# A change to a kernel

A Trainium2 kernel in raw Bass. Each change is traced through the code before it is run; then its result is given, and at the end why.

## The inputs

From the reference program:

~~~python
D_MODEL = 1024
BATCH = 1
SEQ = 512
DEPTH = 1
EPS = 1e-6
NEG_INF = -1e30
FORCE_SCORE = 1e4
N_BRANCH = 3
GMLP_WIDTH = 1024
GMLP_GROUPS = 4
GMLP_GROUP_DIM = GMLP_WIDTH // GMLP_GROUPS
GMLP_CHUNK = 128
NSA_HEADS = 16
NSA_KV_GROUPS = 4
NSA_HEAD_DIM = 64
NSA_HPG = NSA_HEADS // NSA_KV_GROUPS
NSA_Q_WIDTH = NSA_HEADS * NSA_HEAD_DIM
NSA_KV_WIDTH = NSA_KV_GROUPS * NSA_HEAD_DIM
CMP_BLOCK = 32
CMP_STRIDE = 16
CMP_HIDDEN = 256
SEL_BLOCK = 64
SEL_TOP_N = 16
WINDOW = 512
NSA_Q_CHUNK = 64
RNN_WIDTH = 1024
RNN_HEADS = 16
RNN_HEAD_DIM = RNN_WIDTH // RNN_HEADS
CONV_WIDTH = 4
LRU_C = 8.0
D_FF = -(-8 * D_MODEL // (3 * 256)) * 256
IN_SPLITS = (GMLP_WIDTH, GMLP_WIDTH, NSA_Q_WIDTH, 6 * NSA_KV_WIDTH, N_BRANCH * NSA_HEADS, RNN_WIDTH, RNN_WIDTH, N_BRANCH * D_MODEL)
D_IN = sum(IN_SPLITS)
DEPTH_2 = 2
HEAD_DIM = 64
N_HEADS_A = 8
N_HEADS_B = 8
N_KV_HEADS_B = 2
DILATED_BRANCHES = ((128, 1), (512, 4), (2048, 16))
WINDOW_B = 128
REL_BUCKETS = 32
RWKV_HEAD = 64
def setup_inputs(seed=0):
    out = dict(first_inputs(seed))
    for name, value in second_inputs(seed + 1).items():
        if name != "x":
            out[name + "_2"] = value
    return out
def setup_inputs(seed=0):
    import zlib
    import numpy as np
    out = dict(_drawn_inputs(seed))
    spreads = {}
    factors = {'gmlp_ln_b': 2.707,
     'nsa_pe_k': 8.0,
     'rnn_ba': 4.947,
     'rnn_bx': 3.595,
     'attn_sink_2': 8.0,
     'rk_gn_w_2': 2.744,
     'rk_gn_b_2': 6.57,
     'rk_w1_2': 6.127,
     'rk_w2_2': 5.954}
    for name, (base, spread) in spreads.items():
        noise = np.random.default_rng([zlib.crc32(name.encode()), seed]).standard_normal(out[name].shape)
        drawn = base * np.exp(spread * noise) if base else spread * noise
        out[name] = __import__('jax').numpy.asarray(drawn.astype(out[name].dtype))
    for name, factor in factors.items():
        out[name] = (out[name] * factor).astype(out[name].dtype)
    return out
~~~

## The kernel

This version passes the check below. Parts that the changes do not touch are left out, as marked.

~~~python
import math
import numpy as np
import concourse.bass as bass
from concourse import mybir
F32 = mybir.dt.float32
F32R = mybir.dt.float32r
BF16 = mybir.dt.bfloat16
ALU = mybir.AluOpType
ACT = mybir.ActivationFunctionType
AX = mybir.AxisListType
P = 128
S = 512
D = 1024
NB = D // P
QT = S // P
PIECE = 2048
UNIT = 1024
# ... lines 18 to 25 left out
NMLP = MLP // P
HMLP = NMLP // 2
# ... lines 28 to 37 left out
NSA_WIDE = 1280
# ... lines 39 to 53 left out
PIECES, PIECE0, SPLIT, SPLIT0 = [], {}, [], {}
# ... lines 55 to 57 left out
        SPLIT0[_name] = len(SPLIT)
# ... lines 59 to 72 left out
def before_in_ring(s):
    s -= 3
    while s >= 0 and not ringed(s):
        s -= 3
# ... lines 77 to 83 stand in the diff
        self.nc, self.sems, self.counts, self.values = nc, {}, {}, {}
        self.counting = True
# ... lines 86 to 91 left out
    def at(self, *event):
        if self.counting:
            return self.values.get(event)
        return self.values[event]
class Lane:
    def __init__(self, name, e, signals):
        self.name, self.e, self.signals, self.met, self.newest = name, e, signals, {}, None
    def wait_ge(self, mark):
        if mark is None or self.signals.counting:
            return
        sem, value = mark
        if self.met.get(sem.name, 0) < value:
            self.met[sem.name] = value
            self.e.wait_ge(sem, value)
    def up(self, name, *events, by=1):
        s = self.signals
        s.counts[name] = s.counts.get(name, 0) + by
        self.newest = (s.semaphore(name), s.counts[name])
        for event in events:
            s.values[event] = self.newest
        return self.newest[0], by
    def mark(self, *event):
        self.signals.values[event] = self.newest
# ... lines 115 to 122 left out
def memory(nc, I, out):
    g = Core()
    g.I, g.out, g.sig = I, out, Signals(nc)
    g.at = g.sig.at
    base = -(-nc.sbuf_base // 64) * 64
    g.psum = [nc.alloc_psum_tensor(f"bank{i}", [P, 512], F32) for i in range(4)]
    g.psum_pair = nc.alloc_psum_tensor("banks4_5", [P, 1024], F32)[:, :]
    g.psum += [g.psum_pair[:, 0:512], g.psum_pair[:, 512:1024]]
    g.psum += [nc.alloc_psum_tensor(f"bank{i}", [P, 512], F32) for i in range(6, 8)]
    g.bank_of, g.bank_last, g.turn, g.rotating = {}, {}, 0, ROT
    def area(name, at, n, dtype=F32):
        assert at + n <= (nc.sbuf_usable_end - base) // 4, (name, at, n)
        return nc.alloc_sbuf_tensor_at(name, [P, n], dtype, offset=base + 4 * at)[:, :]
# ... lines 136 to 143 left out
        t.name, t.weights, t.last, t.kt, t.nx, t.next = name, weights, weights[-1], kt, next_norm, next_weights
        t.out, t.gain, t.next_gain, t.parts, t.turned = out, gains[:, 0:D], gains[:, D:2 * D], parts, turned
        t.junk, t.stage = junk, stage
        return t
    class Shelf:
        def __init__(self, name, at, size):
            self.ap, self.top, self.size = area(name, at, size), 0, size
        def take(self, n):
            a = self.ap[:, self.top:self.top + n]
            self.top += n
            assert self.top <= self.size, (self.top, self.size)
            return a
        def take3(self, a, b):
            return three(self.take(a * b), b)
# ... lines 158 to 161 left out
    W0 = SLOT0 + 6 * UNIT
# ... lines 163 to 167 left out
    g.vec, at = {}, 0
    for name, n in VECS:
        g.vec[name] = g.vec_t[:, at:at + n]
        at += n
    g.ident, g.tri, g.bd, g.bdm = (k.take(P) for _ in range(4))
    g.eps = k.take(4)
    g.st = k.take3(QT, 8)
# ... lines 175 to 189 left out
    L.st = three(a.take(QT * 4), 4)
    L.uT = a.take3(NB, S)
    L.pre = Core()
    L.pre.nx, L.pre.out, L.pre.next_gain, L.pre.parts, L.pre.turned = "pre_mix", by_tokens(L.yB), L.yC[:, 0:2, :].rearrange(
        "p a b -> p (a b)"), L.hs, None
# ... lines 195 to 205 left out
    own = a.take(3 * NSA_WIDE)
# ... lines 207 to 279 left out
    for layer in range(2):
        M = Core()
        g.M.append(M)
        at = W0 + layer * 2 * NB * S
# ... lines 284 to 288 left out
    R = Core()
    g.R = R
    a = Shelf("rwkv", W0, 3 * NB * S + 4 * S)
    R.kv = a.take(2 * NB * S).rearrange("p (a b s) -> p a b s", a=2, s=S)
    R.rT = a.take3(NB, S)
    R.kT, R.vT = R.kv[:, 0], R.kv[:, 1]
    R.hT = R.vT
    R.lw, R.la = a.take(S), a.take(S)
    R.tg = a.take3(2, S)
# ... lines 298 to 307 stand in the diff
    R.LK = a.take(2048).rearrange("p (a u t) -> p a u t", a=2, t=CH)
    R.X = a.take3(2 * NCH, CH)
    lows = [area(f"scan_low{j}", SLOT0 + 3 * UNIT + (SPLIT0["w_ro"] + j) % 3 * UNIT, UNIT) for j in range(3)]
    R.Y, R.XT = three(lows[0], CH), [three(q, CH) for q in lows[1:]]
    a = Shelf("scan_head", W3 + 2 * NB * S, 2 * NB * S)
    R.eye, R.centre = a.take(CH), a.take(CH)
    R.rm = a.take(S)
    R.wd = [a.take3(2, P) for _ in range(2)]
    R.halves = a.take(48)
    R.w0h, R.a0h, R.ka2, R.omka = R.halves[:, 0:16], R.halves[:, 16:32], R.halves[:, 32:40], R.halves[:, 40:48]
    R.kkh = a.take(8)
    R.kk = a.take(S)
    R.sg, R.ta, R.kd = (a.take3(2, S) for _ in range(3))
    R.e1 = a.take(1056)
    ed = [R.e1[:, 522 * d:522 * d + 522] for d in range(2)]
    R.e0 = three(R.e1[:, 0:1044], 522)[:, :, 1:521].rearrange("p d (c t) -> p d c t", t=65)[:, :, :, 0:CH]
    R.e1s = [three(ed[0][:, 2:522], 65)[:, :, 0:CH], three(ed[1][:, 0:520], 65)[:, :, 0:CH]]
    R.wcs = [a.take3(2, NCH) for _ in range(3)]
    R.BB, R.KB = (a.take3(2, S) for _ in range(2))
    a = Shelf("scan_b", W3, 2 * NB * S)
    R.LM = [a.take3(2 * NCH, CH) for _ in range(2)]
    R.G1, R.TBK = [a.take3(2 * NCH, CH) for _ in range(2)], [a.take3(4 * NCH, CH) for _ in range(2)]
    R.TB, R.TK = [q[:, 0:2 * NCH] for q in R.TBK], [q[:, 2 * NCH:4 * NCH] for q in R.TBK]
    a = Shelf("scan_c", W3 + 4 * NB * S, END - W3 - 4 * NB * S)
    R.wg = [a.take3(2, P) for _ in range(2)]
    R.lm = a.take(2 * 6 * CH).rearrange("p (d l a) -> p d l a", d=2, l=6)
    R.mM = a.take(4 * CH).rearrange("p (d a t) -> p d a t", d=2, a=2)
    assert 48 <= a.top - 16 * CH and a.top <= 48 + 3 * S
    R.TV = [a.take3(NCH, CH) for _ in range(2)]
    R.U, R.SA, R.Sb, R.Sw = (a.take3(2, CH) for _ in range(4))
    R.oS, R.sq = a.take3(2, S), a.take(S)
    R.ys = pair("rwkv_y", W0, NB * S)
    heads_at = W3 + 2 * NB * S
    R.apart = {"ro_unit0": pair("ro_unit0", heads_at + 1208 + S, UNIT), "ro_unit2": pair("ro_unit2", W3 + 4 * UNIT, UNIT),
               "ro_unit3": pair("ro_unit3", W3, UNIT)}
    R.sqs = [R.sq, R.KB[:, 1, :]]
    late_rates = area("last_gate", W0 + 3 * NB * S, 2 * S)
    R.gates = {NB - 2: R.kd, NB - 1: three(late_rates, S)}
# ... lines 346 to 353 left out
    R.t = outcome("rwkv_out", ("w_ro",), NB, "mlp1", "w_m110", rwkv_out, rwkv_gains, g.M[1].hs, stage="rwkv_out")
# ... lines 355 to 359 left out
def bank(g, pe, key, i=None):
    if i is None:
        i = g.turn % g.rotating
        g.turn += 1
    if i in g.bank_last:
        pe.wait_ge(g.at("drained", g.bank_last[i]))
    g.bank_last[i] = key
    g.bank_of[key] = i
    return g.psum[i]
# ... lines 369 to 371 left out
def fence(g, lane, phase):
    for other in ("pe", "act", "dve", "pool"):
        lane.wait_ge(g.at("end", phase, other))
# ... lines 375 to 393 left out
def act_unit(g, act, s):
    piece, raw = raw_unit(g, s)
    act.wait_ge(g.at("landed", piece))
    if s in ENTRY:
        for event in entry_free(s):
            act.wait_ge(g.at(*event))
    elif before_in_ring(s) >= 0:
        act.wait_ge(g.at("unit_read", before_in_ring(s)))
    act.e.activation(halves(g, s)[0], raw, ACT.Copy).then_inc(*act.up("act_unit_high", ("high", s)))
def low_unit(g, lane, s):
    piece, raw = raw_unit(g, s)
    hi, lo = halves(g, s)
    lane.wait_ge(g.at("high", s))
    lane.e.tensor_tensor(lo, raw, hi.bitcast(F32), ALU.subtract).then_inc(*lane.up(f"{lane.name}_unit_low", ("low", s)))
# ... lines 408 to 435 left out
        ps = bank(g, pe, key)
# ... lines 437 to 458 left out
def pe_token_gemm(g, pe, name, sets, part, ready):
    for n in range(sets):
        banks = [bank(g, pe, (name, (n, qt))) for qt in range(QT)]
        for k in range(NB):
# ... lines 463 to 477 left out
            if k % 2 == 1:
                pe.mark("unit_read", s)
# ... lines 480 to 485 stand in the diff
        if f % 2 and s < GROUP_END[GROUP_OF[name]]:
# ... lines 487 to 537 left out
def pe_half_block(g, pe, t, nb, half):
    key, s, at = (t.next, nb), SPLIT0[t.next] + nb, 2 * P * half
    ps = g.psum[g.bank_of[key]] if half else bank(g, pe, key)
    pe.wait_ge(g.at("high", s))
    pe.wait_ge(g.at("low", s))
    for k in range(NB):
        hi, lo = (w[:, k * P:(k + 1) * P] for w in halves(g, s))
        xh, xl = (x[:, at:at + 2 * P] for x in cols(t.parts, k))
        for q in (2 * half, 2 * half + 1):
            pe.wait_ge(g.at("part_high", (t.nx, q, k // 4)))
            pe.wait_ge(g.at("part_low", (t.nx, q, k // 4)))
# ... lines 549 to 564 left out
def pe_out_gemm(g, pe, name, kt, part, ready, t=None):
    for n in range(2):
        banks = [bank(g, pe, (name, (n, q))) for q in range(QT)]
        late = LATE if t and n else 0
        for k, q in [(k, q) for k in range(kt - late) for q in range(QT)] + [(k, q) for q in range(QT) for k in range(kt - late, kt)]:
# ... lines 570 to 587 left out
            if f % 2 and q == QT - 1:
                pe.mark("unit_read", s)
    if t and t.nx:
        for q in (2, 3):
            pe_turn(g, pe, t, q)
def pe_turn(g, pe, t, q):
    for c in range(2):
# ... lines 595 to 601 stand in the diff
        act.wait_ge(g.at("gathered", t.name, n, q))
        if q >= 2 or n:
# ... lines 604 to 607 left out
    act.e.activation(dst, src, ACT.Square, accum_out=g.st[:, q, n:n + 1]).then_inc(*act.up("act_norm", ("squared", t.name, n, q)))
def act_out_root(g, act, t, q):
    act.wait_ge(g.at("squared", t.name, 1, q))
    act.wait_ge(g.at("first_mean", t.name, q))
    act.e.activation(g.st[:, q, 3:4], g.st[:, q, 1:2], ACT.Sqrt, scale=1.0 / D, bias=g.st[:, q, 2:3]).then_inc(
        *act.up("act_norm", ("root", t.name, q)))
def act_pre_root(g, act, t, q):
    act.e.activation(t.out[:, q, :], g.x[:, q, :], ACT.Square, accum_out=g.st[:, q, 5:6]).then_inc(*act.up("act_norm"))
    act.wait_ge(act.newest)
    act.e.activation(g.st[:, q, 6:7], g.st[:, q, 5:6], ACT.Sqrt, scale=1.0 / D, bias=g.eps[:, 0:1]).then_inc(
        *act.up("act_norm", ("root", t.nx, q)))
def turned_block(g, lane, t, q, c):
    return filled(g, lane, ("turned", t.nx, q, c))[:, :].rearrange("p (j t) -> p j t", t=P)
def turned_part(t, part, q, c):
# ... lines 622 to 635 stand in the diff
def turned_events(nx, k):
    return [(part, (nx, q, k // 4)) for q in range(QT) for part in ("part_high", "part_low")]
def act_seam(g, act, t, steps):
    for what, i in steps:
        if what == "unit":
            act_unit(g, act, i)
        else:
            act_out_square(g, act, t, *i)
    act.e.activation(g.st[:, 0, 3:4], g.eps[:, 0:1], ACT.Sqrt).then_inc(*act.up("act_norm"))
    act.wait_ge(act.newest)
    for q in range(QT):
# ... lines 647 to 650 left out
        act.wait_ge(g.at("stream_new", t.name, q))
# ... lines 652 to 655 left out
def act_out(g, act, t):
    for what, i in out_steps(t.last, t.kt, True):
        if what == "unit":
            act_unit(g, act, i)
        else:
            act_out_square(g, act, t, *i)
    units = list(first_units(t.next)) if t.next else []
    for q in range(QT):
        act_out_square(g, act, t, 1, q)
        act_out_root(g, act, t, q)
        if not t.nx:
# ... lines 667 to 679 stand in the diff
    dve.wait_ge(g.at("first_part", t.name, n, q))
    dve.e.tensor_tensor(out, out, ps[:, :], ALU.add).then_inc(
# ... lines 682 to 689 left out
def dve_first_mean(g, dve, t, q):
    dve.wait_ge(g.at("squared", t.name, 0, q))
    dve.e.tensor_scalar(g.st[:, q, 2:3], g.st[:, q, 0:1], 1.0 / D, EPS, ALU.mult, ALU.add).then_inc(
        *dve.up("dve_norm", ("first_mean", t.name, q)))
def dve_stream(g, dve, t, q):
    dve.wait_ge(g.at("root", t.name, q))
    dve.e.reciprocal(g.st[:, q, 4:5], g.st[:, q, 3:4]).then_inc(*dve.up("dve_norm"))
# ... lines 697 to 700 left out
    dve.e.scalar_tensor_tensor(x, t.out[:, q, :], g.st[:, q, 4:5], x, ALU.mult, ALU.add).then_inc(
        *dve.up("dve_stream", ("stream_new", t.name, q)))
def dve_normed(g, dve, t, q):
# ... lines 704 to 709 stand in the diff
    for what, i in steps:
        if what == "unit":
            low_unit(g, dve, i)
# ... lines 713 to 729 left out
def dve_out(g, dve, t):
# ... lines 731 to 739 left out
    units = list(first_units(t.next)) if t.next else []
    for q in range(QT):
        if t.junk:
            dve_out_sum(g, dve, t, 1, q)
        if t.nx and q:
# ... lines 745 to 762 stand in the diff
    pool.wait_ge(g.at("gains", t.name))
# ... lines 764 to 767 left out
def first_part_copies(g, lane, t):
    for what, i in out_steps(t.weights[0], t.kt, False):
        if what == "unit":
            act_unit(g, lane, i) if lane.name == "act" else low_unit(g, lane, i)
        elif turns(i[1]) == lane.name:
            key = (t.weights[0], i)
            drain_copy(g, lane, key, t.out[:, i[1], half_of(i[0])], filled(g, lane, key)[:, :], ("first_part", t.name, *i))
# ... lines 775 to 782 left out
def drain_copy(g, lane, key, dst, src, *events, last=True):
    events = events + ((("drained", key),) if last else ())
    if lane.name == "act":
        return lane.e.activation(dst, src, ACT.Copy).then_inc(*lane.up("act_drained", *events))
    return lane.e.tensor_copy(dst, src).then_inc(*lane.up("dve_drained", *events))
# ... lines 788 to 791 left out
def pe_front(g, pe):
# ... lines 793 to 800 left out
    for fb in range(NB):
        ps = bank(g, pe, ("mixed", fb))
# ... lines 803 to 806 left out
        m.then_inc(*pe.up("pe_mixed", ("filled", ("mixed", fb))))
    end(g, pe, "front")
def act_front(g, act):
# ... lines 810 to 812 left out
    units = first_units("w_v")
# ... lines 814 to 828 left out
        half, qt = i
# ... lines 830 to 832 left out
    for what, i in gemm_steps("w_u", NB, range(NB)):
# ... lines 834 to 838 left out
        if i < QT:
            act.wait_ge(g.at("centred", i))
            act.wait_ge(act.newest)
            act.e.activation(L.sqs, L.V[:, i, :], ACT.Square, accum_out=L.st[:, i, 1:2]).then_inc(*act.up("act_ln"))
        if i == QT - 1:
            act.wait_ge(act.newest)
            act.e.activation(L.st[:, :, 2], L.st[:, :, 1], ACT.Sqrt, scale=1.0 / D, bias=g.eps[:, 0:1]).then_inc(
                *act.up("act_ln", ("deviations",)))
    end(g, act, "front")
def dve_front(g, dve):
    L, st = g.L1, g.L1.st
    dve.wait_ge(g.at("first_gain"))
    units = first_units("w_v")
# ... lines 852 to 866 left out
        for qt in range(QT):
# ... lines 868 to 870 left out
    dve.e.tensor_tensor(st[:, :, 0], sums[:, 0], sums[:, 1], ALU.add).then_inc(*dve.up("dve_ln"))
    dve.wait_ge(dve.newest)
    dve.e.tensor_scalar(st[:, :, 0], st[:, :, 0], 1.0 / D, None, ALU.mult).then_inc(*dve.up("dve_ln"))
    dve.wait_ge(dve.newest)
    for qt in range(QT):
        dve.e.tensor_scalar(L.V[:, qt, :], L.V[:, qt, :], st[:, qt, 0:1], None, ALU.subtract).then_inc(
            *dve.up("dve_ln", ("centred", qt)))
    for what, i in gemm_steps("w_u", NB, range(NB)):
# ... lines 879 to 881 left out
        if i == QT - 1:
            dve.wait_ge(g.at("deviations"))
            dve.e.reciprocal(st[:, :, 3], st[:, :, 2]).then_inc(*dve.up("dve_ln"))
            dve.wait_ge(dve.newest)
        if i >= QT:
            qt = i - QT
            dve.e.scalar_tensor_tensor(L.V[:, qt, :], L.V[:, qt, :], st[:, qt, 3:4], L.lng, ALU.mult, ALU.mult).then_inc(
# ... lines 889 to 891 left out
    for fb in range(NB):
        dve.wait_ge(g.at("u", fb))
        ps = filled(g, dve, ("mixed", fb))
        dve.e.tensor_tensor(L.yA[:, fb, :].rearrange("p (n t) -> p n t", t=P), ps[:, :].rearrange("p (n t) -> p n t", t=P),
                            L.bsB[:, fb // 2, :].unsqueeze(1).broadcast_to((P, QT, P)), ALU.add).then_inc(
            *dve.up("dve_drained", ("drained", ("mixed", fb))))
# ... lines 898 to 900 left out
def pool_front(g, pool):
    L, I = g.L1, g.I
    pool.e.memset(g.eps[:, 0:1], EPS).then_inc(*pool.up("pool_set"))
    pool.e.memset(g.eps[:, 1:2], GN_EPS).then_inc(*pool.up("pool_set", ("eps",)))
    pool.e.dma_start(L.pre.next_gain, I["gains"][0, :].partition_broadcast(P)).then_inc(*pool.up("first_gain_landed", ("first_gain",), by=16))
    pool.e.dma_start(g.ident, I["ident"][:, :]).then_inc(*pool.up("ident_landed", ("ident",), by=16))
    pool.wait_ge(g.at("landed", 0))
    for dst, src in ((g.vec_t, I["vecs"][:, :]), (g.tri, I["tri"][:, :]), (g.bd, I["bd"][:, :])):
        pool.e.dma_start(dst, src).then_inc(*pool.up("consts_landed", ("consts",), by=16))
    for dst, src in ((L.lng, I["ln_g"][0, :].partition_broadcast(P)), (L.lnb, I["ln_b"][0, :].partition_broadcast(P)),
                     (L.wsT, I["wsT"].rearrange("p (a b) -> p a b", b=P)),
                     (L.bsB, I["bs"][0, :].partition_broadcast(P).rearrange("p (a b) -> p a b", b=P))):
        pool.e.dma_start(dst, src).then_inc(*pool.up("ln_landed", ("ln_consts",), by=16))
# ... lines 914 to 921 left out
    ps = bank(g, pe, "gates")
# ... lines 923 to 932 left out
    ps = bank(g, pe, "gates_t")
    pe.wait_ge(g.at("drained", "gates"))
    for qt in range(QT):
# ... lines 936 to 951 left out
def act_nsa_in(g, act):
# ... lines 953 to 964 left out
    for what, i in gemm_steps("w_kv", NB, range(8)):
        if what == "unit":
            act_unit(g, act, i)
        elif turns(i) == "act":
            for n, (dst, src) in enumerate(kv_parts(L, i, filled(g, act, ("w_kv", i)))):
                drain_copy(g, act, ("w_kv", i), dst, src, last=n == 3)
    ps = filled(g, act, "gates_t")
# ... lines 972 to 974 left out
def dve_nsa_in(g, dve):
# ... lines 976 to 984 left out
    for what, i in gemm_steps("w_kv", NB, range(8)):
        if what == "unit":
            low_unit(g, dve, i)
        elif turns(i) == "dve":
            for n, (dst, src) in enumerate(kv_parts(L, i, filled(g, dve, ("w_kv", i)))):
                drain_copy(g, dve, ("w_kv", i), dst, src, last=n == 3)
            if i == 6:
                drain_copy(g, dve, "gates", L.gT[0:48, :], filled(g, dve, "gates")[0:48, :])
    end(g, dve, "nsa_in")
def pool_nsa_in(g, pool):
    L, I = g.L1, g.I
    fence(g, pool, "front")
    pool.e.dma_start(L.gw, I["w_gate"][:, :]).then_inc(*pool.up("gate_w_landed", ("gate_w_loaded",), by=16))
    pool.e.dma_start(L.w2, I["w_cmp2"].rearrange("p (a b c) -> p a b c", a=2, b=2)).then_inc(
        *pool.up("w2_landed", ("w2_loaded",), by=16))
    pool.e.dma_start(L.cneg, I["cneg"].rearrange("p (a b) -> p a b", b=NCMP)).then_inc(*pool.up("cneg_landed", by=16))
    pool.e.dma_start(L.rv, I["rowvalid"][:, :]).then_inc(*pool.up("cneg_landed", ("cneg_loaded",), by=16))
# ... lines 1002 to 1029 left out
    ps = bank(g, pe, "kc")
# ... lines 1031 to 1041 left out
    ps = bank(g, pe, "vc")
# ... lines 1043 to 1049 left out
    for qt in range(QT):
        ps = bank(g, pe, ("cmp", qt))
# ... lines 1052 to 1061 left out
        ps = filled(g, act, ("hid", c))
# ... lines 1063 to 1071 left out
    for qt in range(QT):
        act.wait_ge(g.at("cmp_shifted", qt))
        act.e.activation(L.Pc[:, qt], L.Pc[:, qt], ACT.Exp).then_inc(*act.up("act_cmp_exp", ("cmp_exp", qt)))
    for qt in (1, 3):
# ... lines 1076 to 1082 left out
    ps = filled(g, dve, "kc")
# ... lines 1084 to 1091 left out
    for qt in range(QT):
        ps = filled(g, dve, ("cmp", qt))
# ... lines 1094 to 1097 left out
    for qt in range(QT):
# ... lines 1099 to 1108 left out
    for qt in range(QT):
        dve_compress_weights(g, dve, qt)
    for qt in (0, 2):
# ... lines 1112 to 1134 left out
    at = 0
# ... lines 1136 to 1173 left out
    for qt, at in score_blocks(i):
        for ps in banks:
            end_of = at + (qt + 1) * P
            pe.e.matmul(ps[:, end_of - P:end_of], L.identb, L.maskb, start=at == 0, stop=False, skip_group_check=True)
    for qt, at in score_blocks(i):
# ... lines 1179 to 1186 left out
        for par, ps in enumerate(banks):
# ... lines 1188 to 1193 left out
        ps = bank(g, pe, ("pt", n, i, par))
        for kt, at in weight_blocks(i):
# ... lines 1196 to 1205 left out
    for kt, at in weight_blocks(i):
# ... lines 1207 to 1215 left out
        ps = bank(g, pe, ("cpt", hh, par))
        for qt in range(QT):
# ... lines 1218 to 1229 left out
    for qt in range(QT):
# ... lines 1231 to 1253 left out
        ps = filled(g, act, ("score", n, i, par))
        act.wait_ge(g.at("maximum", n, par, SCORE_SETS[i][-1]))
        for qt, at in score_blocks(i):
# ... lines 1257 to 1294 left out
        ps = filled(g, dve, ("score", n, i, par))
        if n >= 3:
            dve.wait_ge(g.at("weights_read", n - 3))
        for qt, at in score_blocks(i):
# ... lines 1299 to 1312 left out
    for qt in range(2):
# ... lines 1314 to 1344 left out
        for qt in (3, 2):
# ... lines 1346 to 1355 left out
        ps = bank(g, pe, ("ri", nb, j))
# ... lines 1357 to 1374 left out
        at = j * NB + nb
# ... lines 1376 to 1506 left out
def pool_rglru(g, pool):
    L, I = g.L1, g.I
# ... lines 1509 to 1571 left out
    ps = filled(g, dve, key)
# ... lines 1573 to 1690 left out
    ps = bank(g, pe, "vb")
    pe.wait_ge(g.at("drained", ("w_a2", 13)))
    for qt in range(QT):
# ... lines 1694 to 1750 left out
    for qt in range(QT - 1):
        dve_attn_weighted(g, dve, 0, qt)
    for qt in (0, 2):
# ... lines 1754 to 1763 left out
        at = half_of(half)
        ps = filled(g, dve, ("bv", half))
        dve.e.tensor_tensor(A.bv[0:16, at], ps[0:16, :], A.mask[0:16, at], ALU.add).then_inc(
            *dve.up("dve_drained", ("drained", ("bv", half)), ("bv",)))
def pool_attn_in(g, pool):
    A, I = g.A, g.I
# ... lines 1770 to 1792 left out
def pe_attn_scores(g, pe, n, i):
# ... lines 1794 to 1798 left out
    for qt, at in attn_blocks(n, i):
        a0, a1 = keys(n, qt)
        for par, ps in enumerate(banks):
# ... lines 1802 to 1807 left out
        ps = bank(g, pe, ("apt", n, i, par))
        for kt, at in attn_blocks(n, i):
# ... lines 1810 to 1814 left out
def pe_attn_values(g, pe, n, i, o):
# ... lines 1816 to 1818 left out
    for kt, at in attn_blocks(n, i):
        _, a0, a1 = queries(n, kt)
# ... lines 1821 to 1826 left out
    for qt in range(QT):
# ... lines 1828 to 1844 left out
def act_attn_exps(g, act, n, i):
    A = g.A
    m = A.nm[:, n % 3]
    for qt, _ in attn_blocks(n, i):
        a0, a1 = keys(n, qt)
# ... lines 1850 to 1858 left out
def apt_copy(g, lane, n, i, par):
# ... lines 1860 to 1866 left out
    drain_copy(g, lane, key, attn_slot(g, n, i, par)[:, 0:w], filled(g, lane, key)[:, 0:w], key)
def attn_part(g, lane, n):
    return ("w_ao", n), filled(g, lane, ("ao", n))[:, :], cols(g.A.os, n)
def dve_attn_low(g, dve, n):
    low_part(g, dve, *attn_part(g, dve, n))
    dve.mark("drained", ("ao", n))
# ... lines 1873 to 1890 left out
def dve_attn_scores(g, dve, n, i):
    A = g.A
    for par in range(2):
        for qt, at in attn_blocks(n, i):
            a0, a1 = keys(n, qt)
# ... lines 1896 to 1953 left out
def pool_attn_bias(g, pool, n):
    sc = g.I["scratch"]
    for par in range(2):
# ... lines 1957 to 1959 left out
        pool.e.dma_start(g.A.BT[2 * (n % 3) + par], src).then_inc(*pool.up(f"bias_landed{n % 3}{par}", ("bias", n, par), by=16))
# ... lines 1961 to 1999 left out
def act_mlp(g, act, layer):
    M, nm = g.M[layer], f"mlp{layer}"
    fence(g, act, MLP_AFTER[layer])
    for j in range(2):
        name = f"w_m1{layer}{j}"
        for what, i in gemm_steps(name, NB, range(HMLP)):
# ... lines 2006 to 2008 left out
            if i >= 2 or j:
                act.wait_ge(g.at("relu_read", layer, *((j, i - 2) if i >= 2 else (j - 1, HMLP - 2 + i))))
            act.e.activation(M.relu[i % 2], filled(g, act, (name, i))[:, :], ACT.Relu).then_inc(
                *act.up("act_relu", ("relu", layer, j, i), ("drained", (name, i))))
            act.wait_ge(g.at("squared", layer, j, i))
            if j:
                act.wait_ge(g.at("hids_read", layer, 0))
            high_part(g, act, ("hid", layer, j, i), M.square[i % 2], cols(M.hids, i))
        if j == 0:
# ... lines 2018 to 2026 stand in the diff
            if what == "unit":
                low_unit(g, dve, i)
                continue
            q, x = M.relu[i % 2], M.square[i % 2]
            dve.wait_ge(g.at("relu", layer, j, i))
            if i >= 2 or j:
                for event in split_events(("hid", layer) + ((j, i - 2) if i >= 2 else (j - 1, HMLP - 2 + i))):
                    dve.wait_ge(g.at(*event))
            dve.e.tensor_tensor(x, q, q, ALU.mult).then_inc(*dve.up("dve_squared", ("squared", layer, j, i), ("relu_read", layer, j, i)))
            low_part(g, dve, ("hid", layer, j, i), x, cols(M.hids, i))
# ... lines 2037 to 2040 left out
def pool_mlp(g, pool, layer):
    M = g.M[layer]
    fence(g, pool, MLP_AFTER[layer])
# ... lines 2044 to 2049 stand in the diff
NARROW = {1: ("w_rw", 1), 4: ("w_ra", 1), 5: ("w_rg1", 2)}
BESIDE = {0: (1, 2), 2: (4, 3), 3: (5, None)}
# ... lines 2052 to 2054 left out
    for _ in range(done[nb] - (done[nb - 1] if nb else 0)):
        next(first, None)
# ... lines 2057 to 2062 stand in the diff
    for k in range(NB):
        for nb, ps in zip(blocks, banks):
# ... lines 2065 to 2075 left out
            elif nb == blocks[-1]:
                m.then_inc(*pe.up("pe_part"))
# ... lines 2078 to 2083 stand in the diff
            pe_side_gemm(g, pe, name, range(2), part, ready)
        pe_gemm(g, pe, name, NB, range(2 if c == 0 else 0, NB), lambda nb, k: part(k), lambda nb, k: ready(k),
                after=(lambda nb: early(pe, first, nb)) if c == 3 else None)
        small = BESIDE[c][0]
        pe_side_gemm(g, pe, NARROW[small][0], range(NARROW[small][1]), lambda k: mix_parts(g, small, k),
                     lambda k: split_events(("mix", small, k)), after=lambda k: pe.mark("mix_read", small, k))
    end(g, pe, "rwkv_in")
# ... lines 2091 to 2097 stand in the diff
        if before[0] is not None:
            act.wait_ge(g.at("part_low", ("mix",) + before))
    elif c == 1:
        act.wait_ge(g.at("x_kept"))
    else:
        act.wait_ge(g.at("part_low", ("mix", {4: 1, 5: 4}[c], k)))
    act.e.activation(mix_sum(g, c, k), R.hT[:, k, :], ACT.Copy, scale=R.own[:, m:m + 1]).then_inc(*act.up("act_mix", ("mix_own", c, k)))
def act_mix_high(g, act, c, k):
    act.wait_ge(g.at("mix_sum", c, k))
    if c == 3:
        act.wait_ge(g.at("filled", ("w_rr", NB - 1)))
    if c in NARROW:
        before = (c, k - 3) if k >= 3 else ({4: 1, 5: 4}.get(c), (6, 7, 5)[k])
# ... lines 2111 to 2113 left out
def dve_mix_sum(g, dve, c, k):
    R, m = g.R, 8 * c + k
    mp, mn, hT, q = g.vec["mu_prev"], g.vec["mu_next"], R.hT, mix_sum(g, c, k)
    for qt in range(QT):
        dve.wait_ge(g.at("stream", qt, k // 4))
    dve.wait_ge(g.at("mix_own", c, k))
    dve.e.scalar_tensor_tensor(q[:, 1:S], hT[:, k, 0:S - 1], mp[:, m:m + 1], q[:, 1:S], ALU.mult, ALU.add).then_inc(*dve.up("dve_mix"))
    dve.wait_ge(dve.newest)
    dve.e.scalar_tensor_tensor(q[:, 0:S - 1], hT[:, k, 1:S], mn[:, m:m + 1], q[:, 0:S - 1], ALU.mult, ALU.add).then_inc(
# ... lines 2123 to 2128 stand in the diff
            act_mix_own(g, act, other, k)
# ... lines 2130 to 2132 left out
def act_wide_block(g, act, c, nb):
    name = WIDE[c][0]
    if c == 3:
        act.wait_ge(g.at("mix_sum", BESIDE[c][0], nb))
    drain_copy(g, act, (name, nb), {0: g.R.rT, 2: g.R.kT, 3: g.R.vT}[c][:, nb, :], filled(g, act, (name, nb))[:, :])
    if wide_unit(name, nb) is not None:
# ... lines 2139 to 2150 stand in the diff
        for i in range(NB):
            if i + 1 < NB:
# ... lines 2153 to 2157 left out
            if wide is not None:
# ... lines 2159 to 2167 left out
        for what, i in gemm_steps(name, NB, range(n)):
            if what == "unit":
                act_unit(g, act, i)
                continue
            ps = filled(g, act, (name, i))
            dst, f = {1: (R.lw, ACT.Tanh), 4: (R.la, ACT.Copy), 5: (R.tg[:, i, :], ACT.Sigmoid)}[small]
            act.e.activation(dst, ps[:, :], f).then_inc(*act.up("act_drained", ("drained", (name, i))))
# ... lines 2175 to 2189 stand in the diff
            if i < NB:
                dve_mix_sum(g, dve, small, i)
            if wide is not None and i < NB:
                dve_mix_sum(g, dve, wide, i)
            if i == NB:
                if wide is not None:
# ... lines 2196 to 2209 left out
        for what, i in gemm_steps(name, NB, range(n)):
            if what == "unit":
                low_unit(g, dve, i)
    for _ in range(4):
        next(first)
# ... lines 2215 to 2222 stand in the diff
    pool.e.memset(R.e1, 1.0).then_inc(*pool.up("pool_set", ("e1_set",)))
    for k in range(NB - 3, NB):
        for event in split_events(("mix", 3, k)):
            pool.wait_ge(g.at(*event))
    for dst, src in ((R.lm, I["levels"].rearrange("p (d l a) -> p d l a", d=2, l=6)),
                     (R.mM, I["maskM"].rearrange("p (d a t) -> p d a t", d=2, a=2))):
        pool.e.dma_start(dst, src).then_inc(*pool.up("scan_landed", ("scan_consts",), by=16))
# ... lines 2230 to 2239 left out
def pe_heads(pe, out, left, right, start=True, stop=True, cross=0):
    for h in range(2):
        rows, to = slice(64 * h, 64 * h + 64), slice(64 * (h ^ cross), 64 * (h ^ cross) + 64)
# ... lines 2243 to 2248 left out
def pe_quarter(pe, out, left, right, frm, to, start=True, stop=True):
# ... lines 2250 to 2290 left out
def pe_head(g, pe, b):
    R = g.R
# ... lines 2293 to 2295 left out
    ps = bank(g, pe, ("kk2", b))
# ... lines 2297 to 2300 left out
    for d in range(2):
        own, other = slice(64 * d, 64 * d + 64), slice(64 - 64 * d, 128 - 64 * d)
        ps = bank(g, pe, ("decay_in", b, d))
        pe.e.matmul(ps[:, :], R.wd[b % 2][own, 0, :], lw[own], start=True, stop=True, skip_group_check=True).then_inc(
            *pe.up("pe_head", ("filled", ("decay_in", b, d))))
        ps = bank(g, pe, ("rate_in", b, d))
# ... lines 2307 to 2311 left out
def act_head(g, act, b):
    R = g.R
# ... lines 2314 to 2321 left out
    act.e.activation(R.kk, R.kT[:, b, :], ACT.Square, scale=g.vec["k_k"][:, b:b + 1]).then_inc(*act.up("act_head", ("kk_square", b)))
# ... lines 2323 to 2327 left out
    act.e.activation(R.kk, R.kk, ACT.Exp, scale=-0.5).then_inc(*act.up("act_head", ("kk_inverse", b)))
    yield
    for d in range(2):
        at = slice(8 * d + b, 8 * d + b + 1)
# ... lines 2332 to 2343 left out
    act.e.activation(R.kd, R.ta, ACT.Identity, scale=R.ka2[:, b:b + 1], bias=R.omka[:, b:b + 1]).then_inc(*act.up("act_head", ("kd_factor", b)))
# ... lines 2345 to 2355 left out
    for d in range(2):
        last = R.e1s[d][:, :, 0:1] if d else R.e1s[d][:, :, CH - 1:CH]
        act.e.activation(R.wcs[b % 3][:, d, :].unsqueeze(2), last, ACT.Copy).then_inc(*act.up("act_head", ("wc", b)))
    yield
    act.e.activation(R.sg, R.sg, ACT.Exp, scale=DECAY).then_inc(*act.up("act_head", ("e2", b)))
    yield
def dve_head(g, dve, b):
# ... lines 2363 to 2407 left out
    dve.e.scalar_tensor_tensor(R.kd, both(rT), g.vec["r_k"][:, b:b + 1], R.kd, ALU.mult, ALU.mult).then_inc(*dve.up("dve_head", ("bonus_in", b)))
# ... lines 2409 to 2449 left out
def act_rows(g, act, b):
# ... lines 2451 to 2453 left out
    for d in range(2):
        for e in range(2):
            key = ("tbk", b, d, e)
            drain_copy(g, act, key, (R.TB, R.TK)[e][o][:, 8 * d:8 * d + 8, :], packed(filled(g, act, key)[:, :]), key)
# ... lines 2458 to 2896 left out
def ro_free(unit):
    b = NB - 1
    turned = ("filled", ("xt", b, 5, 1))
# ... lines 2900 to 3060 left out
def pe_program(g, pe):
    pe.wait_ge(g.at("ident"))
# ... lines 3063 to 3129 left out
def sp_scan(g, sp):
    R = g.R
    src = g.I["rk2"].rearrange("p (a n) -> p a n", a=4)
    def load(b, name, dst, a):
        sp.e.dma_start(dst[b % 2], src[:, a:a + 2, b * P:(b + 1) * P]).then_inc(*sp.up(f"{name}_landed{b % 2}", (name, b), by=16))
# ... lines 3135 to 3151 left out
def sp_program(g, sp):
    for q in range(QT):
        sp.e.dma_start(g.x[:, q, :], g.I["x"][q * P:(q + 1) * P, :]).then_inc(*sp.up(f"x_first_landed{q}", ("x_loaded", q), by=16))
    units = {}
# ... lines 3156 to 3160 left out
    for i in order:
# ... lines 3162 to 3175 left out
        sp.e.dma_start(g.slots[i % RING][:, 0:n], g.I[name][:, a:a + n]).then_inc(*sp.up(f"weights_landed{i % RING}", ("landed", i), by=16))
    for q in range(QT):
        sp.wait_ge(g.at("stream_new", "mlp1_out", q))
        sp.e.dma_start(g.out[q * P:(q + 1) * P, :], g.x[:, q, :]).then_inc(*sp.up("out_stored", ("out",), by=16))
# ... lines 3180 to 3234 left out
def _layout(x):
# ... lines 3236 to 3274 left out
    for n, s in (("w_rr", "rk_w_r_2"), ("w_rk", "rk_w_k_2"), ("w_rv", "rk_w_v_2")):
# ... lines 3276 to 3281 left out
    o["bs"] = a["gmlp_bs"].reshape(1, -1)
    o["rnn_wa"], o["rnn_wx"] = a["rnn_wa"][0], a["rnn_wx"][0]
# ... lines 3284 to 3290 stand in the diff
    import concourse.bacc as bacc
    from concourse.bass_utils import run_bass_kernel_spmd
    nc = bacc.Bacc("TRN2", target_bir_lowering=False, num_devices=1)
    arrays = _layout(inputs)
    I = {n: nc.dram_tensor(f"in_{n}", a.shape, mybir.dt.from_np(a.dtype), kind="ExternalInput").ap()
         for n, a in arrays.items()}
    I["kept_x"] = nc.dram_tensor("kept_x", (S, D), F32, kind="Internal").ap()
    I["scratch"] = nc.dram_tensor("scratch", (16, 1024), F32, kind="Internal").ap()
# ... lines 3299 to 3302 left out
~~~

## The check

Each version is built for the chip and then run in the instruction-level simulator with its race detector on. The run must end, and the outputs must be finite and agree with the reference within bounds. A version can fail by a data race, a semaphore race, a deadlock, NaN or inf, wrong values, a read of memory that it has not written, or a refusal by the build. The simulator fills memory that was never written with NaN and refuses most reads of bytes that still belong to an earlier tile.

## Change 1, to the kernel above

~~~diff
--- before.py
+++ after.py
@@ -77,7 +77,7 @@
     return s
 VECS = [("conv_w", 32), ("conv_b", 8), ("rnn_ba", 8), ("rnn_bx", 8), ("rnn_lam", 8), ("pe_k", 16), ("pe_v", 16),
         ("mu_prev", 48), ("mu_next", 48), ("k_k", 8), ("k_a", 8), ("r_k", 8), ("gn_w", 8), ("gn_b", 8),
-        ("w0", 16), ("a0", 16)]
+        ("w0", 16), ("a0", 16), ("rk_gain", 8)]
 NVEC = sum(n for _, n in VECS)
 class Signals:
     def __init__(self, nc):
@@ -298,10 +298,13 @@
     W3 = W0 + a.size
     R.mixes = [pair(f"mix{j}", W3 + 2 * j * NB * S, NB * S) for j in range(2)]
     a = Shelf("rwkv_in", W3 + 4 * NB * S, 48 + 3 * S)
-    R.own = a.take(48)
+    a.take(48)
     R.raw = [a.take(S) for _ in range(3)]
     R.small = pair("mix_small", W3 + 4 * NB * S + a.size, 3 * S)
     R.kept = three(x_area, S)
+    a = Shelf("rwkv_own", W3 + 4 * NB * S + 48 + 3 * S + 2 * 3 * S, 48 + QT * P)
+    R.own, R.scaled = a.take(48), a.take3(QT, P)
+    R.diag = area("rwkv_diag", W0, 3 * len(ON_PE) * P).rearrange("p (k a f) -> p k a f", a=3, f=P)
     R.AR = [g.slots[(PIECE0["w_ro"] + (j + 1) % 3) % RING].rearrange("p (d c a t) -> p d c a t", d=2, a=2, t=CH) for j in range(3)]
     R.BR = [x_area[:, 2048 * j:2048 * (j + 1)].rearrange("p (a u t) -> p a u t", a=2, t=CH) for j in range(2)]
     a = Shelf("scan_a", SLOT0, 3 * UNIT)
@@ -480,6 +483,9 @@
 GAINS = {"pre_mix": 0, "merge": 1, "pre_ffn": 2, "ffn": 3, "attn": 4, "attn_out": 5, "mlp0": 6, "mlp0_out": 7, "rwkv": 8, "rwkv_out": 9,
          "mlp1": 10, "mlp1_out": 11}
 LATE = 6
+ON_PE = (5, 6, 7)
+def by_pe(c, k):
+    return c == 0 and k in ON_PE
 def out_steps(name, kt, last):
     for f in range(2 * kt):
         s = SPLIT0[name] + f // 2 + 3
@@ -595,7 +601,11 @@
         ps = bank(g, pe, ("turned", t.nx, q, c))
         pe.wait_ge(g.at("normed", t.nx, q))
         for j in range(4):
-            m = pe.e.transpose(ps[:, j * P:(j + 1) * P], t.out[:, q, (4 * c + j) * P:(4 * c + j + 1) * P], g.ident)
+            at, to = slice((4 * c + j) * P, (4 * c + j + 1) * P), ps[:, j * P:(j + 1) * P]
+            if t.turned is not None:
+                m = pe.e.matmul(to, g.x[:, q, at], g.R.scaled[:, q, :], start=True, stop=True, skip_group_check=True)
+            else:
+                m = pe.e.transpose(to, t.out[:, q, at], g.ident)
         m.then_inc(*pe.up("pe_turned", ("filled", ("turned", t.nx, q, c))))
 def act_out_square(g, act, t, n, q):
     if t.junk:
@@ -622,14 +632,13 @@
     return part.rearrange("p (k t) -> p k t", t=S)[:, 4 * c:4 * c + 4, q * P:(q + 1) * P]
 def act_turned(g, act, t, q):
     if t.turned is not None:
-        drain_copy(g, act, ("turned", t.nx, q, 0), t.turned[:, 0:4, q * P:(q + 1) * P], turned_block(g, act, t, q, 0), ("stream", q, 0))
+        for c in range(2):
+            drain_copy(g, act, ("turned", t.nx, q, c), t.turned[:, 4 * c:4 * c + 4, q * P:(q + 1) * P], turned_block(g, act, t, q, c),
+                       ("stream", q, c))
         return
     for c in range(2):
         high_part(g, act, (t.nx, q, c), turned_block(g, act, t, q, c), [turned_part(t, p, q, c) for p in t.parts])
 def dve_turned(g, dve, t, q):
-    if t.turned is not None:
-        drain_copy(g, dve, ("turned", t.nx, q, 1), t.turned[:, 4:8, q * P:(q + 1) * P], turned_block(g, dve, t, q, 1), ("stream", q, 1))
-        return
     for c in range(2):
         low_part(g, dve, (t.nx, q, c), turned_block(g, dve, t, q, c), [turned_part(t, p, q, c) for p in t.parts])
         dve.mark("drained", ("turned", t.nx, q, c))
@@ -667,13 +676,14 @@
             continue
         if q >= 2:
             act_turned(g, act, t, q - 2)
-            act_unit(g, act, units[q - 2])
+        if q == 3:
+            act_unit(g, act, units[0])
         act.wait_ge(g.at("stream_new", t.name, q))
         act_pre_root(g, act, t, q)
     if t.nx:
         act_turned(g, act, t, 2)
+        act_unit(g, act, units[1])
         act_turned(g, act, t, 3)
-        act_unit(g, act, units[2])
 def dve_out_sum(g, dve, t, n, q):
     out = t.out[:, q, half_of(n)]
     ps = filled(g, dve, (t.last, (n, q)))
@@ -704,6 +714,9 @@
     dve.wait_ge(g.at("root", t.nx, q))
     dve.e.reciprocal(g.st[:, q, 7:8], g.st[:, q, 6:7]).then_inc(*dve.up("dve_norm"))
     dve.wait_ge(dve.newest)
+    if t.turned is not None:
+        dve.e.tensor_scalar(g.R.scaled[:, q, :], g.ident, g.st[:, q, 7:8], None, ALU.mult).then_inc(*dve.up("dve_normed", ("normed", t.nx, q)))
+        return
     dve.e.scalar_tensor_tensor(t.out[:, q, :], g.x[:, q, :], g.st[:, q, 7:8], t.next_gain, ALU.mult, ALU.mult).then_inc(
         *dve.up("dve_normed", ("normed", t.nx, q)))
 def dve_seam(g, dve, t, steps):
@@ -745,18 +758,13 @@
             dve_normed(g, dve, t, q - 1)
         dve_out_gain(g, dve, t, 1, q)
         dve_stream(g, dve, t, q)
-        if t.nx and q >= 2:
-            dve_turned(g, dve, t, q - 2)
     if t.nx:
+        low_unit(g, dve, units[0])
         dve_normed(g, dve, t, 3)
-        low_unit(g, dve, units[0])
-        dve_turned(g, dve, t, 2)
-        dve_turned(g, dve, t, 3)
-        for s in units[1:]:
-            low_unit(g, dve, s)
+        low_unit(g, dve, units[1])
 def pool_gains(g, pool, t):
     for dst, name in ((t.gain, t.name), (t.next_gain, t.nx)):
-        if name:
+        if name and name != "rwkv":
             pool.e.dma_start(dst, g.I["gains"][GAINS[name], :].partition_broadcast(P)).then_inc(
                 *pool.up("gains_landed", ("gains", t.name), by=16))
 def pool_out(g, pool, t):
@@ -2018,9 +2026,22 @@
             first_part_copies(g, act, M.t)
     act_out(g, act, M.t)
     end(g, act, nm)
+def dve_mix_vectors(g, dve):
+    R = g.R
+    prev, nxt = g.vec["mu_prev"], g.vec["mu_next"]
+    factor = g.vec["rk_gain"].unsqueeze(1).broadcast_to((P, 6, NB))
+    dve.e.tensor_tensor(R.own, prev, nxt, ALU.add).then_inc(*dve.up("dve_mix"))
+    dve.wait_ge(dve.newest)
+    dve.e.tensor_scalar(R.own, R.own, -1.0, 1.0, ALU.mult, ALU.add).then_inc(*dve.up("dve_mix"))
+    dve.wait_ge(dve.newest)
+    for q in (R.own, prev, nxt):
+        q = q.rearrange("p (c k) -> p c k", k=NB)
+        dve.e.tensor_tensor(q, q, factor, ALU.mult).then_inc(*dve.up("dve_mix", ("own",)))
 def dve_mlp(g, dve, layer):
     M, nm = g.M[layer], f"mlp{layer}"
     fence(g, dve, MLP_AFTER[layer])
+    if layer == 0:
+        dve_mix_vectors(g, dve)
     for j in range(2):
         name = f"w_m1{layer}{j}"
         for what, i in gemm_steps(name, NB, range(HMLP)):
@@ -2044,6 +2065,13 @@
     if layer == 0:
         pool.wait_ge(g.at("unit_read", SPLIT0["w_m100"]))
     pool_gains(g, pool, M.t)
+    if layer == 0:
+        pool.wait_ge(g.at("own"))
+        pool.wait_ge(g.at("filled", ("w_m101", HMLP - 1)))
+        for n, k in enumerate(ON_PE):
+            for j, q in enumerate((g.R.own, g.vec["mu_prev"], g.vec["mu_next"])):
+                pool.e.tensor_scalar(g.R.diag[:, n, j], g.ident, q[:, k:k + 1], None, ALU.mult).then_inc(
+                    *pool.up("pool_diagonals", ("diagonals",)))
     pool_out(g, pool, M.t)
     end(g, pool, f"mlp{layer}")
 WIDE = {0: ("w_rr", 0), 2: ("w_rk", 1), 3: ("w_rv", 0)}
@@ -2057,6 +2085,8 @@
 def mix_parts(g, c, k):
     return cols(g.R.mixes[WIDE[c][1]], k) if c in WIDE else cols(g.R.small, k % 3)
 def mix_sum(g, c, k):
+    if by_pe(c, k):
+        return g.psum[g.bank_of[("mixed", k)]][:, :]
     return g.R.raw[k % 3] if c in WIDE else g.R.kept[:, k, :]
 def pe_side_gemm(g, pe, name, blocks, part, ready, after=None):
     banks = [bank(g, pe, (name, nb)) for nb in blocks]
@@ -2078,6 +2108,16 @@
         if after:
             after(k)
 def pe_rwkv_in(g, pe, first):
+    for n, k in enumerate(ON_PE):
+        ps, h, d = bank(g, pe, ("mixed", k)), g.R.hT[:, k, :], g.R.diag[:, n]
+        pe.wait_ge(g.at("diagonals"))
+        for q in range(QT):
+            pe.wait_ge(g.at("stream", q, k // 4))
+        pe.e.matmul(ps[:, :], d[:, 0], h, start=True, stop=False, skip_group_check=True)
+        pe.e.matmul(ps[:, 1:S], d[:, 1], h[:, 0:S - 1], start=False, stop=False, skip_group_check=True)
+        pe.e.matmul(ps[:, 0:S - 1], d[:, 2], h[:, 1:S], start=False, stop=True, skip_group_check=True).then_inc(
+            *pe.up("pe_mixed", ("filled", ("mixed", k))))
+        pe.mark("mix_sum", 0, k)
     for c, (name, _) in WIDE.items():
         part, ready = (lambda k: mix_parts(g, c, k)), (lambda k: split_events(("mix", c, k)))
         if c == 0:
@@ -2091,7 +2131,7 @@
 def act_mix_own(g, act, c, k):
     R, m = g.R, 8 * c + k
     for qt in range(QT):
-        act.wait_ge(g.at("stream", qt, k // 4))
+        act.wait_ge(g.at("stream", qt, k // 4 if c in WIDE else 1))
     act.wait_ge(g.at("own"))
     if c in WIDE:
         before = (c, k - 3) if k >= 3 else ({2: 0, 3: 2}.get(c), (6, 7, 5)[k])
@@ -2123,6 +2163,8 @@
         *dve.up("dve_mix", ("mix_sum", c, k)))
 def dve_mix_low(g, dve, c, k):
     low_part(g, dve, ("mix", c, k), mix_sum(g, c, k), mix_parts(g, c, k))
+    if by_pe(c, k):
+        dve.mark("drained", ("mixed", k))
 def act_mix_owns(g, act, c, k):
     for other in BESIDE[c]:
         if other is not None:
@@ -2139,12 +2181,13 @@
         act_unit(g, act, wide_unit(name, nb))
 def act_rwkv_in(g, act, first):
     R = g.R
-    fence(g, act, "mlp0")
     for k in range(NB + 2):
-        if k < NB:
+        if k < NB and not by_pe(0, k):
             act_mix_own(g, act, 0, k)
         if k >= 2:
             act_mix_high(g, act, 0, k - 2)
+        if k == 4:
+            act_unit(g, act, SPLIT0["w_rr"] + 2)
     for c, (name, _) in WIDE.items():
         small, wide = BESIDE[c]
         act_mix_owns(g, act, c, 0)
@@ -2175,15 +2218,12 @@
     end(g, act, "rwkv_in")
 def dve_rwkv_in(g, dve, first):
     R = g.R
-    fence(g, dve, "mlp0")
-    dve.e.tensor_tensor(R.own, g.vec["mu_prev"], g.vec["mu_next"], ALU.add).then_inc(*dve.up("dve_mix"))
-    dve.wait_ge(dve.newest)
-    dve.e.tensor_scalar(R.own, R.own, -1.0, 1.0, ALU.mult, ALU.add).then_inc(*dve.up("dve_mix", ("own",)))
     for k in range(NB + 1):
-        if k < NB:
+        if k < NB and not by_pe(0, k):
             dve_mix_sum(g, dve, 0, k)
         if k:
             dve_mix_low(g, dve, 0, k - 1)
+    low_unit(g, dve, SPLIT0["w_rr"] + 2)
     for c, (name, _) in WIDE.items():
         small, wide = BESIDE[c]
         for i in range(NB + 1):
@@ -2215,8 +2255,10 @@
     end(g, dve, "rwkv_in")
 def pool_rwkv_in(g, pool, first):
     R, I = g.R, g.I
+    for q in range(QT):
+        pool.wait_ge(g.at("stream_new", "mlp0_out", q))
+        pool.e.dma_start(I["kept_x"][q * P:(q + 1) * P, :], g.x[:, q, :]).then_inc(*pool.up("x_stored", ("x_kept",), by=16))
     fence(g, pool, "mlp0")
-    pool.e.dma_start(I["kept_x"].rearrange("(q p) d -> p q d", p=P), g.x).then_inc(*pool.up("x_stored", ("x_kept",), by=16))
     pool.wait_ge(g.at("filled", ("w_rk", NB - 1)))
     for dst, src in ((R.eye, I["eyes"][:, 0:CH]), (R.centre, I["eyes"][:, CH:P]), (R.rm, I["starts"][0, :].partition_broadcast(P))):
         pool.e.dma_start(dst, src).then_inc(*pool.up("head_landed", ("head_consts",), by=16))
@@ -3284,7 +3326,8 @@
     src = {"conv_w": "rnn_conv_w", "conv_b": "rnn_conv_b", "rnn_ba": "rnn_ba", "rnn_bx": "rnn_bx",
            "rnn_lam": "rnn_lam", "pe_k": "nsa_pe_k", "pe_v": "nsa_pe_v",
            "mu_prev": "rk_mu_prev_2", "mu_next": "rk_mu_next_2", "k_k": "rk_k_k_2", "k_a": "rk_k_a_2",
-           "r_k": "rk_r_k_2", "gn_w": "rk_gn_w_2", "gn_b": "rk_gn_b_2", "w0": "rk_w0_2", "a0": "rk_a0_2"}
+           "r_k": "rk_r_k_2", "gn_w": "rk_gn_w_2", "gn_b": "rk_gn_b_2", "w0": "rk_w0_2", "a0": "rk_a0_2", "rk_gain": "rk_gain"}
+    a["rk_gain"] = a["norm_g_2"][1, 0:1]
     o["vecs"] = np.ascontiguousarray(np.concatenate([_vec(a[src[n]]) for n, _ in VECS], 1))
     return o
 def kernel(**inputs):
~~~

### Trace

1. Hunks, in order.
- `VECS` gains `("rk_gain", 8)`, so the vector table grows by 8 columns.
- `R.own` moves from the head of `rwkv_in` to a new shelf after `R.small`, beside `R.scaled` (4x128). `R.diag` is placed at `W0`, 3*3*128 = 1152 words.
- `ON_PE = (5, 6, 7)` and `by_pe`.
- `pe_turn`: for `t.turned`, a matmul of `g.x` with `R.scaled` replaces the transpose.
- `act_turned` drains both halves; the `dve_turned` branch goes.
- `act_out` moves units 0 and 1 and drops unit 2.
- `dve_normed` writes `scaled` instead of `t.out`.
- `dve_out` drops the turned calls and reorders the low units.
- `pool_gains` skips "rwkv".
- `dve_mix_vectors` is new and runs at the start of `dve_mlp(0)`.
- `pool_mlp(0)` writes nine diagonals.
- `mix_sum` returns a PSUM bank for k = 5..7 of c = 0; `pe_rwkv_in` fills those banks.
- `act_mix_own` waits for a different stream half; `dve_mix_low` marks the bank drained.
- ACT and DVE lose `fence(g, ..., "mlp0")`; unit `w_rr`+2 moves into `rwkv_in`.
- The store of `kept_x` becomes four DMAs.
- The host adds `rk_gain`.

2. Algebra of the gain. Formerly `t.out` = x·r·gain was transposed. Now `hT` = x·r, since `lhsT.T @ rhs` with `lhsT = g.x[:, q, at]` (tokens by channels) and a diagonal of r gives channels by tokens, each column scaled by its token's r. The mix is linear in `hT`, and the channel is the partition, so the gain can go into own, prev and next. `own` is formed as 1 − prev − next from the unscaled vectors; only then does the loop multiply all three. Index m = 8c + k agrees with `"p (c k)"`, k=NB. The gain row was `GAINS["rwkv"]` = 8; with four rows per layer and second-layer gains from row 4, that is `norm_g_2[1, 0]`. The printed hT reads are the mix sums, which use scaled vectors for every c. Values close.

3. Order inside `dve_mix_vectors`. Each of the first two instructions is followed by `dve.wait_ge(dve.newest)`. The final three touch separate destinations, and prev and next were last read by the completed first add. `("own",)` takes the third count. Pool waits for it, ACT waits in `act_mix_own`, and `dve_mix_sum` waits for `mix_own`, which carries it back to DVE. Closed.

4. PE mixing, k = 5. The bank is fully written by `d[:, 0]` with start, over 512 columns. Then columns 1..511 add prev times h[0..510], and 0..510 add next times h[1..511]. These match the two printed DVE instructions. The Trainium skill's PSUM page says a first matmul clears the bits of the bank in its quadrants and later ones add where set; the three matmuls are one group in one bank, and 512 fp32 fills exactly one bank. Operands are SBUF and fp32, output PSUM. All four `stream` waits use k // 4 = 1, right for 5, 6 and 7.

5. Who frees that bank? ACT reads it for the high half after `mix_sum`, marked from the `pe_mixed` count. DVE reads it in `low_part`, which subtracts the high half, and then `dve.mark("drained", ("mixed", k))`. The low must follow the high, so drained covers both reads, and the two engines are not in the bank together. Three held banks plus two for the c = 0 side gemm make five; the side gemm needs only that mixes 0..7 arrive, which ACT and DVE do without PE. `raw` reuse still waits on lows 6, 7 and 5 of c = 0, later than the true last users 3, 4 and 2. No cycle.

6. `R.diag` lies in the first quarter of `R.kv`, inside kT (W0..W0+4096); hT starts at W0+4096, so the two are disjoint. Layer 0's own area also starts at `W0`. Pool waits for `("filled", ("w_m101", HMLP - 1))`, the last gemm to read the MLP input. PE waits for `diagonals`, whose value is the ninth increment. kT is written by ACT after `filled` of `w_rk`, behind the mixed matmuls on PE. Does the wait before `pool_out` stall w_m101? Nothing printed in that gemm needs `pool_out`. Closed as far as printed.

7. `R.own` and `R.scaled`: relative to W3+4*NB*S the shelf starts at 48 + 1536 + 3072 = 4656. `R.small` ends there. `scan_c` takes 512+768+256+1024+512+1024+512 = 4608 words, so it stays below. Does an MLP buffer lie at that place while `own` lives through mlp0? The lines allotting those buffers, `END` and `rwkv_gains` are left out, so this cannot be decided; the shelf passes only the `area` limit check.

8. The four `act_out` trips. q = 2: square, root, turned(0), wait stream 2. q = 3: square, root, turned(1), unit 0, wait stream 3. DVE at q = 2 does normed(1), and at q = 3 normed(2), then stream(3), then low of unit 0, whose high precedes ACT's wait for stream 3. normed(3) needs ACT's `act_pre_root` for 3, which needs only stream 3. Then turned(2), unit 1, turned(3); low of unit 1 follows normed(3). Without its turned work DVE no longer waits for PE's turned blocks here. No deadlock. In `rwkv_in`, unit 2's high is at k = 4 and its low after the loop. The side gemm uses blocks 0 and 1, units 0 and 1, so the mix loop never needs unit 2.

9. Removed fences. ACT's first write of `raw` or `mixes` waits for `stream` at all q. `stream(3, 0)` follows PE's turned block 3, after the whole output gemm (the Trainium skill's PE page: MATMULs start and complete in program order). That block needs normed(3), after DVE's stream(3). After it DVE has only the low of unit 1, in the unit ring. PE's remaining turned matmuls read `g.x` and `scaled` only. Pool's half of the final output must feed `dve_stream`, in lines left out. Afterwards, up to its own `mlp0` fence, Pool prints only the x stores.

10. `R.kept` lies on `g.x`, now read by PE too. For c = 1, `act_mix_own` waits stream half 1 for every q even when k < 4; half 1 is filled after half 0, so every PE read of x is done. The store: `x_kept` takes the value 64 after four DMAs of 16, and only this total is awaited. The Trainium skill's DMA page warns of intermediate values on a shared semaphore; none is used. Each store waits for `stream_new` of its q, and the rows are the same as before. Closed.

11. `act_pre_root` squares into `t.out[:, q, :]` after `stream_new`; PE no longer reads `t.out`, so no new hazard. The parts path of `dve_out` lost its `dve_turned`: `act_out` prints for the MLPs, mlp0 with `turned` and the last without `nx`, while `act_seam` exists for others. Pool's new operands are SBUF only. `g.ident` is known landed through the fences after PE's `ident` wait.

12. No fault was found in the printed order, values or banks. The riskiest new access is PE reading `g.x` while `kept` later overwrites it, closed by `k // 4 if c in WIDE else 1`. The remaining doubt is the unseen placement of `own` and `scaled` during mlp0. The forecast is a pass.

Verdict before the run: it passes the check (chance of passing: 77 in 100).

### Result

The version deadlocked.

~~~text
DeadlockException: Deadlock detected!
simulate(): machine quiescent with 7 timeline(s) still parked — deadlock:
  Core 0: DVE waits for PE, PE waits for ACT, ACT waits for DVE.
  Core 0: DVE is stuck at I-22991 (TensorTensor, kernel.py:903): pe_mixed (Sem103) is 8 and must be >= 9. PE I-9715 (Matmult, kernel.py:2118) would add 1, but comes 8138 instructions after I-743, where PE is stuck; 2 more instructions would add to it.
  Core 0: PE is stuck at I-743 (EventSemaphore, just before kernel.py:449): act_unit_high (Sem121) is 19 and must be >= 20. ACT I-19517 (Activation, kernel.py:405) would add 1, but comes 1 instruction after I-19516, where ACT is stuck; 344 more instructions would add to it.
  Core 0: ACT is stuck at I-19516 (EventSemaphore, just before kernel.py:405): dve_gmlp (Sem149) is 5 and must be >= 8. DVE I-22993 (TensorTensor, kernel.py:907) would add 1, but comes 1 instruction after I-22991, where DVE is stuck; 2 more instructions would add to it.
  Core 0: PL is stuck at I-27498 (EventSemaphore, just before kernel.py:1005): dve_gmlp (Sem149) is 5 and must be >= 8. DVE I-22993 (TensorTensor, kernel.py:907) would add 1, but comes 1 instruction after I-22991, where DVE is stuck; 2 more instructions would add to it.
  Core 0: SP is stuck at I-28102 (EventSemaphore, just before kernel.py:3218): act_unit_high (Sem121) is 19 and must be >= 20. ACT I-19517 (Activation, kernel.py:405) would add 1, but comes 1 instruction after I-19516, where ACT is stuck; 344 more instructions would add to it.
~~~

## Trying a fix

DVE stands at the first-layer `dve_front` addition for `fb` 5: `dve_gmlp` is 5, and `pe_mixed` is 8 where 9 is demanded. `pe_front` already files `("filled", ("mixed", fb))` for 0 to 7, as counts 1 to 8. The change's `bank(g, pe, ("mixed", k))` and `pe.up` file the same keys for 5, 6 and 7 as counts 9 to 11. `values` keeps only the last, so the front waits for PE I-9715 in `pe_rwkv_in`, while PE at I-743 waits for ACT, and ACT for DVE's `dve_gmlp`. The same slip overwrites `bank_of` and, through `dve.mark`, the `drained` events. A repair must give the new banks their own key at all four places. The shared semaphore may stay: PE raises it in program order.

~~~diff
--- before.py
+++ after.py
@@ -2087,5 +2087,5 @@
 def mix_sum(g, c, k):
     if by_pe(c, k):
-        return g.psum[g.bank_of[("mixed", k)]][:, :]
+        return g.psum[g.bank_of[("rwkv_mixed", k)]][:, :]
     return g.R.raw[k % 3] if c in WIDE else g.R.kept[:, k, :]
 def pe_side_gemm(g, pe, name, blocks, part, ready, after=None):
@@ -2110,5 +2110,5 @@
 def pe_rwkv_in(g, pe, first):
     for n, k in enumerate(ON_PE):
-        ps, h, d = bank(g, pe, ("mixed", k)), g.R.hT[:, k, :], g.R.diag[:, n]
+        ps, h, d = bank(g, pe, ("rwkv_mixed", k)), g.R.hT[:, k, :], g.R.diag[:, n]
         pe.wait_ge(g.at("diagonals"))
         for q in range(QT):
@@ -2117,5 +2117,5 @@
         pe.e.matmul(ps[:, 1:S], d[:, 1], h[:, 0:S - 1], start=False, stop=False, skip_group_check=True)
         pe.e.matmul(ps[:, 0:S - 1], d[:, 2], h[:, 1:S], start=False, stop=True, skip_group_check=True).then_inc(
-            *pe.up("pe_mixed", ("filled", ("mixed", k))))
+            *pe.up("pe_mixed", ("filled", ("rwkv_mixed", k))))
         pe.mark("mix_sum", 0, k)
     for c, (name, _) in WIDE.items():
@@ -2165,5 +2165,5 @@
     low_part(g, dve, ("mix", c, k), mix_sum(g, c, k), mix_parts(g, c, k))
     if by_pe(c, k):
-        dve.mark("drained", ("mixed", k))
+        dve.mark("drained", ("rwkv_mixed", k))
 def act_mix_owns(g, act, c, k):
     for other in BESIDE[c]:
~~~

With distinct keys, `dve_front` waits for counts 1 to 8 again and reads the front's own banks, while the new banks keep their own `filled` and `drained` events. No semaphore or byte of space is added. The remaining risk is a second fault that the early deadlock hid: the placement of `own` and `scaled` during mlp0, and the removed fences, rest partly on left-out lines. A pass is likelier than not. Chance of passing: 76 in 100.

The patched version deadlocked.

~~~text
DeadlockException: Deadlock detected!
simulate(): machine quiescent with 19 timeline(s) still parked — deadlock:
  core 0 I-20224: parked on SemWait { wait: SyncWait { sync_type: semaphore, id: 110, ant_name: Some("pe_ri"), wait_mode: sem_ge_imm, wait_value: Some(1), wait_reg: None }, receive_overhead_ns: 8 }
  core 0 I-20226: parked on DeviceAcquire { device: Engine { engine: Activation, component: WAIT_STAGE }, role: OTHER, parts: DeviceParts { mask: 65535, mode: 0 } }
  core 0 I-20228: parked on DeviceAcquire { device: Engine { engine: Activation, component: WAIT_STAGE }, role: OTHER, parts: DeviceParts { mask: 65535, mode: 0 } }
  core 0 I-23871: parked on SemWait { wait: SyncWait { sync_type: semaphore, id: 133, ant_name: Some("act_ri"), wait_mode: sem_ge_imm, wait_value: Some(2), wait_reg: None }, receive_overhead_ns: 7 }
[cut]
~~~

### A second try, on top of the first

The first deadlock is gone: DVE no longer stands at `pe_mixed`, and the run has reached the RG-LRU phase. A second fault, hidden before, shows there. ACT's I-20224 waits for `pe_ri` 1, so PE has not finished its first `("ri", nb, j)` matmul; the DVE-side wait for `act_ri` 2 follows from that. The report is cut before PE's line. The likely cause is the same slip: `pool_mlp` files the bare `("diagonals",)`, and left-out `pool_rglru`, which has to lay out `rnn_wa` and `rnn_wx` per head, likely files that name too. `values` keeps the last mark, so the RG-LRU matmul would wait for the diagonals of mlp0, which come after it. The repair gives the new event its own name where Pool files it and PE awaits it.

~~~diff
--- before.py
+++ after.py
@@ -2072,5 +2072,5 @@
             for j, q in enumerate((g.R.own, g.vec["mu_prev"], g.vec["mu_next"])):
                 pool.e.tensor_scalar(g.R.diag[:, n, j], g.ident, q[:, k:k + 1], None, ALU.mult).then_inc(
-                    *pool.up("pool_diagonals", ("diagonals",)))
+                    *pool.up("pool_diagonals", ("rwkv_diagonals",)))
     pool_out(g, pool, M.t)
     end(g, pool, f"mlp{layer}")
@@ -2111,5 +2111,5 @@
     for n, k in enumerate(ON_PE):
         ps, h, d = bank(g, pe, ("rwkv_mixed", k)), g.R.hT[:, k, :], g.R.diag[:, n]
-        pe.wait_ge(g.at("diagonals"))
+        pe.wait_ge(g.at("rwkv_diagonals"))
         for q in range(QT):
             pe.wait_ge(g.at("stream", q, k // 4))
~~~

With its own name the new event can no longer replace an earlier mark, so the first `ri` matmul waits only for what its phase supplies, while PE in `pe_rwkv_in` still waits for the ninth diagonal. The `pool_diagonals` counter would merely go on counting in Pool's order. The cut report leaves PE's wait unseen, and the placement of `own` and `scaled` remains unproved; both weigh against a pass, though the name fits well. Chance of passing: 77 in 100.

The patched version passed the check.

The pass bears out both renamings; the second try changed only `diagonals`, so another, earlier use of that name must exist, though its place in left-out `pool_rglru` was a guess and stays unprinted. The patch cures both collisions and gives up nothing of the change; no further collision is printed. The first try covered every place of the bank key; it did not check the change's other new name, `diagonals`. The patched version was not run on a chip.

## Why change 1 failed

The rule comes from the code: `up` runs `s.values[event] = self.newest`, so event names are keys of one dictionary, and a later signal under an old name moves the earlier reader's threshold. The same rule decides the second fault, over `diagonals`. Before the change, distinct names kept the early phases' marks intact.

A chip would hang too: the wrong threshold is in the program, and its waits close the cycle of DVE, PE and ACT that the message names.

The trace in hindsight. Step 4's statements about the bank's contents are true. Step 5 went wrong: it checked the bank's release and its `dve.mark("drained", ("mixed", k))` as though the names were new, and its "No cycle" is false. Its clause "which ACT and DVE do without PE" is also false for mixes 5 to 7, whose sums PE makes; PE issues those before the side gemm, so that slip is not the cause of the deadlock. The collision of indices 5 to 7 could be worked out from the printed `pe_front` and `dve_front`.

Step 6 took `diagonals` to have one producer, and its "Closed as far as printed" did not ask who else used the name. No other use is printed, so this one could only be suspected; the runs of the two tries show it.

Step 8's "No deadlock" holds for the `act_out` and `dve_out` order that it followed, but it did not look at the early phases, which now wait for a late one. Step 12's "No fault was found in the printed order" passed over the printed `mixed` collision.

To carry over. When a change adds an event or bank key to a shared dictionary where the last writer wins, search the whole kernel for that key, index range included. For each overlap, work out the value the earlier reader will now wait for, or the bank it will now read.
